# A change to a kernel

A Trainium2 kernel in raw Bass. Each change is traced through the code before it is run; then its result is given, and at the end why.

## The inputs

From the reference program:

~~~python
D_MODEL = 1024
BATCH = 1
SEQ = 256
DEPTH = 1
EPS = 1e-6
HG_HEADS = 8
HG_KDIM = 128
HG_VDIM = 128
HG_CHUNK = 64
HG_WIDTH_K = HG_HEADS * HG_KDIM
HG_WIDTH_V = HG_HEADS * HG_VDIM
MLA_HEADS = 8
MLA_Q_RANK = 384
MLA_KV_RANK = 256
MLA_NOPE = 128
MLA_ROPE = 64
MLA_VDIM = 128
MLA_QK_DIM = MLA_NOPE + MLA_ROPE
ROPE_THETA = 10000.0
Q_BLOCK = 128
N_BRANCH = 2
IN_SPLITS = (HG_WIDTH_K, HG_WIDTH_K, HG_WIDTH_V, HG_WIDTH_V, MLA_Q_RANK, MLA_KV_RANK, MLA_ROPE, D_MODEL, D_MODEL)
IN_COLS = sum(IN_SPLITS)
N_GROUPS = 8
EXPERTS_PER_GROUP = 8
N_EXPERTS = N_GROUPS * EXPERTS_PER_GROUP
TOP_K_IN_GROUP = 2
EXPERT_FF = 512
MOE_BLOCK = 128
HEAD_DIM = 64
MOBA_HEADS = 8
MOBA_BLOCK = 256
MOBA_TOPK = 3
MOBA_Q_CHUNK = 8
DSA_HEADS = 8
DSA_TOPK = 256
DSA_Q_CHUNK = 16
IDX_HEADS = 8
IDX_DIM = 64
MEM_LEN = 256
X_HEADS = 4
X_HEAD_DIM = 128
RMS_EPS = 1e-6
N_BRANCH_2 = 3
MOBA_W = MOBA_HEADS * HEAD_DIM
DSA_W = DSA_HEADS * HEAD_DIM
X_W = X_HEADS * X_HEAD_DIM
NEG_INF = -jnp.inf
def setup_inputs(seed=0):
    out = dict(first_inputs(seed))
    for name, value in second_inputs(seed + 1).items():
        if name != "x":
            out[name + "_2"] = value
    return out
def setup_inputs(seed=0):
    import zlib
    import numpy as np
    out = dict(_drawn_inputs(seed))
    spreads = {}
    factors = {'hg_out_norm_w': 3.606,
     'mla_q_norm_w': 8.0,
     'mla_kv_norm_w': 6.854,
     'router_group_b': 3.869,
     'router_expert_b': 8.0,
     'g_in_2': 5.936,
     'b_merge_2': 8.0,
     'g_mem_2': 8.0}
    for name, (base, spread) in spreads.items():
        noise = np.random.default_rng([zlib.crc32(name.encode()), seed]).standard_normal(out[name].shape)
        drawn = base * np.exp(spread * noise) if base else spread * noise
        out[name] = __import__('jax').numpy.asarray(drawn.astype(out[name].dtype))
    for name, factor in factors.items():
        out[name] = (out[name] * factor).astype(out[name].dtype)
    return out
~~~

## The kernel

This version passes the check below. Parts that the changes do not touch are left out, as marked.

~~~python
from contextlib import ExitStack
import numpy as np
import concourse.bass as bass
from concourse import mybir
F32 = mybir.dt.float32
F32R = mybir.dt.float32r
I32 = mybir.dt.int32
U32 = mybir.dt.uint32
ALU = mybir.AluOpType
ACT = mybir.ActivationFunctionType
AX = mybir.AxisListType
P = 128
S = 256
NT = S // P
D = 1024
KC = D // P
EPS = 1e-6
NEG = -1e30
USED = -3e38
SLOTS = 4
SLOT = 4096
HH = 8
XH = 4
HG_SCALE = 128 ** -0.5
MLA_Q, MLA_KV, MLA_ROPE = 384, 256, 64
MLA_SCALE = 192 ** -0.5
NG, NE_G, FF = 8, 8, 512
NEXP = NG * NE_G
CAP = 32
EG = 4
GROUPS = NEXP // EG
SEL = 128
TOPK = 64
LEVELS = [1, 2, 4, 8, 16, 32, 64]
C_ID, C_EPS, C_VEC, C_CAUS, C_LEV = 0, 128, 136, 336, 464
C_TRI = C_LEV + 128 * (len(LEVELS) + 1)
C_ONE, C_IOTA, C_IOTA8, C_INVF, C_COS, C_SIN, C_REV8 = (C_TRI + x for x in (128, 256, 288, 296, 328, 392, 456))
NCONST = C_REV8 + 8
# ... lines 39 to 55 left out
    half = 32
# ... lines 57 to 77 left out
def units_2():
    u = [("iq", 4096), ("ikw", 4608), ("dq", 2048), ("dv", 3072), ("dk", 2560), ("mv", 1024), ("mq", 0),
         ("dg", 3584), ("mk", 512), ("mg", 1536)]
    u = [(n, "w_in_2", c, 72 if n == "ikw" else 512, 8) for n, c in u]
    u += [("xq", "w_in_2", 4680, 512, 8), ("xg", "w_in_2", 5192, 512, 8)]
    u += [(f"gl{i}", "w_in_2", 5704 + 512 * i, 512, 8) for i in range(6)]
    u += [("um", "w_up_moba_2", 0, 1024, 4), ("ud", "w_up_dsa_2", 0, 1024, 4), ("ux", "w_up_cross_2", 0, 1024, 4)]
    u += [(f"w2{i}", "w_out_2", 512 * i, 512, 8) for i in range(2)]
    return u
UNITS_1, UNITS_2 = units_1(), units_2()
UNITS_MEM = [("xk", "w_mem_kv_2", 0, 512, 8), ("xva", "w_mem_kv_2", 512, 256, 8), ("xvb", "w_mem_kv_2", 768, 256, 8)]
CAUSAL = [(0, 0, 8, 1), (1, 0, 4, 2), (1, 4, 4, 2)]
CROSS = [(0, 0, 4, 2), (1, 0, 4, 2)]
CHUNKS = [("mla", c) for c in CAUSAL] + [("dsa", c) for c in CAUSAL] + [("moba", c) for c in CAUSAL] + \
         [("cross", c) for c in CROSS]
def slots(kind, nh):
    return list(range(nh)) if kind == "cross" else [*range(0, nh, 2), *range(1, nh, 2)]
def level_blocks(n):
    if n < 6:
        return [(32 * j, 32 * j, 32) for j in range(4)]
    if n == 6:
        return [(64 * j, 64 * j + 32, 32) for j in range(2)]
    return [(32 * j, 64, 64) for j in range(2)]
def in_pairs(kind, nh):
    at = list(enumerate(slots(kind, nh)))
    return at if kind == "cross" else [at[i + n] for i in range(nh // 2) for n in (0, nh // 2)]
def index_at(i, nk):
    return i % 2, (i // 2) * nk
def plan():
    p = []
    def proj(*names):
        p.extend(("proj", n, "P") for n in names)
    def soft(g):
        p.extend([("scores", g, "A"), ("soft", g, "")])
# ... lines 112 to 219 left out
PLAN = plan()
USE, FULL_AT = {}, {}
def count_uses():
    n = dict.fromkeys(("P0", "P1", "A", "B"), 0)
    turn = 0
    for name, arg, regions in PLAN:
        use = {}
        for r in regions:
            if r == "P":
                r, turn = f"P{turn}", 1 - turn
            n[r] += 1
            use[r] = n[r]
        USE[name, arg] = use
count_uses()
SEQ = {g: n for n, g in enumerate(arg for name, arg, _ in PLAN if name == "scores")}
AT = {n: g for g, n in SEQ.items()}
STEP_UNIT = {f"uq{i}{c}": f"uq{i}" for i in range(2) for c in "np"}
STEP_UNIT |= {n: "ukv" for n in ("kn0", "kn1", "vm0", "vm1")}
STEP_UNIT |= {f"u{c}{i}": f"u{c}" for c in "mdx" for i in range(2)}
LAST = {"uq0": "uq0p", "uq1": "uq1p", "ukv": "vm1", "um": "um1", "ud": "ud1", "ux": "ux1"}
CHUNKS_G = [("w1", 0), ("w1", 1), ("w3", 0), ("w3", 1), ("w2", 0), ("w2", 1)]
NC_G = len(CHUNKS_G)
PAIRS = GROUPS // 2
def build(nc, ins, out):
    with ExitStack() as ctx:
        def sb(name, shape, dt=F32):
            return ctx.enter_context(nc.sbuf_tensor(name, shape, dt))
        def sem(name):
            return ctx.enter_context(nc.semaphore(name))
        ring = sb("ring", [P, SLOTS, SLOT])
        X = sb("X", [P, NT, D])
        consts = sb("consts_sb", [P, NCONST])
        arena = sb("arena", [P, 14 * 2048])
        small = sb("small", [P, 512])
# ... lines 254 to 261 left out
        def area(a, *shape, off=0):
            n = int(np.prod(shape))
            ap = arena[:, a * 2048 + off:a * 2048 + off + n]
            if len(shape) == 1:
                return ap
            names = "abcd"[:len(shape)]
            kw = {names[i]: shape[i] for i in range(len(shape))}
            return ap.rearrange(f"p ({' '.join(names)}) -> p {' '.join(names)}", **kw)
# ... lines 270 to 273 left out
        GA, GB, GH = area(9, KC, S), area(10, KC, S), area(11, NT, D)
        C = area(13, NT, 704)
# ... lines 276 to 295 left out
        L = area(12, NT, 72)
        lrow = area(12, NT, 8, off=256)
        PAD = NEXP + EG
# ... lines 299 to 303 left out
        xm, xo = area(0, NT, D), area(5, NT, D)
        xT_mid, junk, junk2 = area(10, KC, S), area(12, NT, D), area(2, NT, D)
# ... lines 306 to 321 left out
        gl = [area(0, KC, S), area(1, KC, S), area(2, KC, S)]
        wrow, wrow_f = consts[:, C_LEV:C_TRI], area(8, D, off=1024)
        ps = {"P0": ctx.enter_context(nc.psum_tensor("psP0", [P, 1024], F32)),
              "P1": ctx.enter_context(nc.psum_tensor("psP1", [P, 1024], F32)),
              "A": ctx.enter_context(nc.psum_tensor("psA", [P, 1024], F32)),
              "B": ctx.enter_context(nc.psum_tensor("psB", [P, 1024], F32))}
# ... lines 328 to 330 left out
        full = {r: sem(f"full_{r}") for r in ps}
# ... lines 332 to 361 left out
        sel_ready, pos_step = sem("sel_ready"), sem("pos_step")
        selW_ready, selT_full, selT_copied = sem("selW_ready"), sem("selT_full"), sem("selT_copied")
        gathered, xs_ready = sem("gathered"), sem("xs_ready")
        gate_read, hid_ready, turned, hidT_ready = sem("gate_read"), sem("hid_ready"), sem("turned"), sem("hidT_ready")
        no_rows = sem("no_rows")
        y_copied, scattered, added = sem("y_copied"), sem("scattered"), sem("added")
        o_summed, index_added = sem("o_summed"), sem("index_added")
        weighed, mid_squares, mid_roots = sem("weighed"), sem("mid_squares"), sem("mid_roots")
        mid_ready = sem("mid_ready")
        ONE_UP = {"act": (gate_read, selT_copied, y_copied), "dve": (hid_ready, pos_step)}
        def one_up(e, name):
            for s in ONE_UP[name]:
                e.sem_inc(s, 1)
        stored = sem("stored")
        w2_tile, x_done, x_squared, x_rooted, x_out = (sem(n) for n in ("w2_tile", "x_done", "x_squared", "x_rooted", "x_out"))
        final_sums = sem("final_sums")
        block = ctx.enter_context(nc.Block())
        def wait_full(e, key, region=None):
            for r, n in USE[key].items():
                if region in (None, r):
                    e.wait_ge(full[r], n)
        def wait_empty(e, key, region=None):
            for r, n in USE[key].items():
                if region in (None, r):
                    e.wait_ge(empty[r], n)
        def region_of(key):
            return list(USE[key])[0]
        def may_fill(e, key, region=None):
            for r, n in USE[key].items():
                if region in (None, r) and n > 1:
                    e.wait_ge(empty[r], n - 1)
        def bc(ap, shape, axis):
            return ap.unsqueeze(axis).broadcast_to(shape)
        unit_at = {}
        for lands, units in ((landed, UNITS_1), (landed2, UNITS_2)):
            for n, u in enumerate(units):
                unit_at[u[0]] = (n % SLOTS, lands[n % SLOTS], 16 * (n // SLOTS + 1), u)
        def unit_ap(name):
            slot, _, _, (_, _, _, cols, kc) = unit_at[name]
            return ring[:, slot, 0:kc * cols].rearrange("p (k n) -> p k n", k=kc)
        def wait_unit(e, name):
            e.wait_ge(unit_at[name][1], unit_at[name][2])
        def chunk_stats(g):
            base = 64 + 24 * (SEQ[g] % 2)
            return [small[:, base + 8 * i:base + 8 * i + CHUNKS[g][1][2]] for i in range(3)]
        def chunk_of(c):
            return held[c % 4], chunk_in[c % 4]
        SCATTER = [(0, 0, 0), (0, 1, 512), (1, 0, 0), (1, 1, 512)]
# ... lines 410 to 412 left out
            def gather():
                for k in range(KC):
                    for t in range(NT):
                        mm = pe.matmul(zA[:, k * P:(k + 1) * P], xnf[:, t, k * P:(k + 1) * P],
                                       selA[:, t].rearrange("p j c -> p (j c)"), start=(t == 0), stop=(t == NT - 1))
                    if k % 4 == 3:
                        mm.then_inc(gathered, 1)
            def wait_chunk(pair, c):
                pe.wait_ge(chunk_in[c % 4], pair * 48 + 16 * (c // 4 + 1))
            def up(pair, c, z, x, half):
                wait_chunk(pair, c)
                for k in range(4):
                    for j in range(EG):
                        mm = pe.matmul(z[j * CAP:(j + 1) * CAP, :], x[:, 4 * half + k, j * CAP:(j + 1) * CAP],
                                       held[c % 4][:, k // 2, j, (k % 2) * 512:(k % 2 + 1) * 512],
                                       start=(half == 0 and k == 0), stop=(half == 1 and k == 3))
                mm.then_inc(used, 1)
# ... lines 430 to 444 left out
            def scatter(parts):
                for n in parts:
                    t, half, c = SCATTER[n]
                    pe.matmul(zA[:, c:c + 512], selTs[:, t * P:(t + 1) * P],
                              ysb[:, half * 512:(half + 1) * 512], start=True, stop=True).then_inc(scattered, 1)
# ... lines 450 to 457 left out
            def memory_keys(o):
                pe.wait_ge(xk_copied, o) if o else pe.wait_ge(xk_in, 16)
                for k in range(KC):
                    mm = pe.matmul(ps["B"][:, 768:1024], wxk[:, k, o * P:(o + 1) * P], memT[:, k, :],
                                   start=(k == 0), stop=(k == KC - 1))
                mm.then_inc(xk_made, 1)
            def memory_values(t):
                pe.wait_ge(xv_copied, t) if t else pe.wait_ge(xvb_in, 16)
                for k in range(KC):
                    mm = pe.matmul(ps["B"][:, 768:1024], memT[:, k, t * P:(t + 1) * P], wxvb[:, k],
                                   start=(k == 0), stop=(k == KC - 1))
                mm.then_inc(xv_made, 1)
# ... lines 470 to 522 left out
            def scatter_last(n):
                t, half, _ = SCATTER[n]
                pe.wait_ge(y_copied, last * 2 + half)
                pe.matmul(ps["AB"[t]][:, half * 512:half * 512 + 512], selTs[:, t * P:(t + 1) * P],
                          ysb[:, half * 512:(half + 1) * 512], start=True, stop=True).then_inc(scattered, 1)
            def turn_rows(n):
                t, half, _ = SCATTER[n]
                pe.wait_ge(added, last * 4 + (n + 1))
                for i in range(4 * half, 4 * half + 4):
                    tr = pe.transpose(ps["AB"[t]][:, i * P:(i + 1) * P], X[:, t, i * P:(i + 1) * P], ident)
                tr.then_inc(full["AB"[t]] if half else raw_half, 1)
# ... lines 534 to 546 left out
            def keys_copy(o):
                act.wait_ge(xk_made, o + 1)
                act.activation(xkT[:, o, :], ps["B"][:, 768:1024], ACT.Copy).then_inc(xk_copied, 1)
            def values_copy(t):
                act.wait_ge(xv_made, t + 1)
                act.activation(xvb[:, t, :], ps["B"][:, 768:1024], ACT.Copy).then_inc(xv_copied, 1)
# ... lines 553 to 589 left out
            def first_of(row, top, one):
                link(dve.tensor_reduce(top, row, AX.X, ALU.max))
                for t in range(NT):
                    x = dve.scalar_tensor_tensor(out=place[:, t, :], in0=row[:, t, :], scalar=top[:, t:t + 1], in1=rev8,
                                                 op0=ALU.is_equal, op1=ALU.mult)
                link(x)
                link(dve.tensor_reduce(first, place, AX.X, ALU.max))
                link(tt(one, rev2, bc(first, [P, NT, 8], 2), ALU.is_equal))
# ... lines 598 to 638 left out
        def select(dve, tt, columns):
            iota = consts[:, C_IOTA:C_IOTA + CAP].unsqueeze(1).unsqueeze(1).broadcast_to([P, NT, EG, CAP])
            p4 = pos[:, :, columns].unsqueeze(3).broadcast_to([P, NT, EG, CAP])
            tt(selA, iota, p4, ALU.is_equal).then_inc(sel_ready, 1)
# ... lines 643 to 646 left out
            def rows(it, x):
                for h in range(2):
                    dve.wait_ge(gathered, it * 2 + (h + 1))
                    tt(x[:, 4 * h:4 * h + 4, :], ps["A"][:, 512 * h:512 * h + 512].rearrange("p (k n) -> p k n", k=4),
                       bc(vec[:, V_FFN + 4 * h:V_FFN + 4 * h + 4], [P, 4, SEL], 2), ALU.mult).then_inc(xs_ready, 1)
            def add(it, *parts):
                for n in parts:
                    t, half, c = SCATTER[n]
                    dve.wait_ge(scattered, it * 4 + (n + 1))
                    dst = X[:, t, half * 512:(half + 1) * 512]
                    tt(dst, dst, ps["A"][:, c:c + 512], ALU.add).then_inc(added, 1)
# ... lines 658 to 680 left out
            def add_last(n):
                t, half, _ = SCATTER[n]
                dve.wait_ge(scattered, last * 4 + (n + 1))
                dst = X[:, t, half * 512:(half + 1) * 512]
                tt(dst, dst, ps["AB"[t]][:, half * 512:half * 512 + 512], ALU.add).then_inc(added, 1)
            def rows_copy(t):
                r = "AB"[t]
                wait_full(dve, ("norm", "mid"), r)
                tt(xT_mid[:, 4:KC, t * P:(t + 1) * P], ps[r][:, 512:1024].rearrange("p (k n) -> p k n", k=4),
                   bc(vec[:, V_MID + 4:V_MID + KC], [P, 4, P], 2), ALU.mult).then_inc(empty[r], 1)
# ... lines 691 to 701 left out
        def _(sp):
# ... lines 703 to 710 left out
            def load(units, n):
                name, tensor, c0, cols, kc = units[n]
                if n >= SLOTS:
                    prev = units[n - SLOTS][0]
                    key = ("proj", LAST.get(prev, prev))
                    r = region_of(key)
                    sp.wait_ge(full[r], USE[key][r])
                slot, land, _, _ = unit_at[name]
                dst = ring[:, slot, 0:kc * cols].rearrange("p (k n) -> p k n", k=kc)
                src = ins[f"u_{name}"].rearrange("p (k n) -> p k n", k=kc)
                sp.dma_start(dst, src).then_inc(land, 16)
# ... lines 722 to 731 left out
            sp.dma_start(wxk, ins["u_xk"].rearrange("p (k n) -> p k n", k=KC)).then_inc(xk_in, 16)
            wait_full(sp, ("scores", 2))
            sp.dma_start(wxvb, ins["u_xvb"].rearrange("p (k n) -> p k n", k=KC)).then_inc(xvb_in, 16)
            wait_full(sp, ("proj", "wb1"))
# ... lines 736 to 754 left out
            with sp.Fori(1, PAIRS) as q:
                pair_loads(0, q, False)
            sp.wait_ge(rounds_ready, 1)
            rounds = sp.value_load(ints[0:1, 2:3], min_val=0, max_val=S // CAP - 1) + 1
            with sp.If(rounds > 1):
                with sp.Fori(1, rounds) as r:
                    with sp.Fori(0, PAIRS) as q:
                        pair_loads(r, q, False)
            for n in range(len(UNITS_2)):
                if n < SLOTS:
                    sp.wait_ge(used, rounds * (GROUPS * NC_G) - (2 if n < 2 else 1))
                if UNITS_2[n][0] == "um":
                    sp.wait_ge(index_added, 6)
                    sp.dma_start(wrow_f, ins["g_final_2"].unsqueeze(0).broadcast_to([P, D])).then_inc(row_in, 16)
                load(UNITS_2, n)
            for n, (t, half) in enumerate(((0, 0), (0, 1), (1, 0), (1, 1))):
                part = slice(512 * half, 512 * half + 512)
                sp.wait_ge(x_out, n + 1)
                sp.dma_start(out[0, t * P:(t + 1) * P, part], xo[:, t, part]).then_inc(stored, 16)
            sp.wait_ge(stored, 64)
        @block.gpsimd
        def _(pool):
            pool.wait_ge(rounds_ready, 1)
            wait_full(pool, ("proj", "xva"))
            pool.memset(selTs, 0.0)
            pool.memset(ysb, 0.0).then_inc(no_rows, 1)
        @block.tensor
        def _(pe):
            def transposes(key, src_of, region, n, done=True):
                may_fill(pe, key, region)
                for i in range(n):
                    mm = pe.transpose(ps[region][:, i * P:(i + 1) * P], src_of(i), ident)
                mm.then_inc(full[region], 1)
            begun = {}
            def proj(key, name, lhs_of, rhs_of, kc, outs):
# ... lines 790 to 800 left out
                if stop_at == len(dsts) * kc:
                    mm.then_inc(full[r], 1)
            def rows_out(cols):
                return lambda z: [z[:, t * 512:t * 512 + cols] for t in range(NT)]
            def feats_out(z):
                return [z[:, c * S:(c + 1) * S] for c in range(4)]
            def feature_major(key, name, src, kc=8, c0=0, stride=P):
                w = unit_ap(STEP_UNIT.get(name, name))
                proj(key, name, lambda o, k: w[:, k, c0 + o * stride:c0 + o * stride + P],
                     lambda o, k: src[:, k, :], kc, feats_out)
            def token_major(key, name, src, kc=8, w=None, cols=512):
                w = unit_ap(name) if w is None else w
                proj(key, name, lambda o, k: src[:, k, o * P:(o + 1) * P],
                     lambda o, k: w[:, k], kc, rows_out(cols))
# ... lines 815 to 818 left out
            for name, arg, _ in PLAN:
# ... lines 820 to 829 left out
                elif name == "root_row":
# ... lines 831 to 834 left out
                    for t in range(NT):
                        mm = pe.matmul(ps[r][:, t * P:(t + 1) * P], row_of, diag[:, t, :], start=True, stop=True)
                    mm.then_inc(full[r], 1)
                elif name == "xT":
                    pass
                elif name == "proj" and arg == "wo1":
# ... lines 841 to 849 left out
                    for k in range(KC):
                        mm = pe.matmul(z[:, 512:1024], Y[:, k, P:S], w[:, k], start=(k == 0), stop=(k == KC - 1))
                        if k == 3:
                            pe.wait_ge(x_sum, 1)
                            may_fill(pe, ("xT", 1), "A")
                            for i in range(4, KC):
                                tr = pe.transpose(ps["A"][:, i * P:(i + 1) * P], X[:, 0, i * P:(i + 1) * P], ident)
                            tr.then_inc(full["A"], 1)
                    mm.then_inc(full[region_of(key)], 1)
                elif name == "proj" and arg == "rt":
# ... lines 860 to 862 left out
                    def logits(t):
                        for k in range(KC):
                            mm = pe.matmul(z[:, t * 512:t * 512 + 72], hT[:, k, t * P:(t + 1) * P], rtw[:, k],
                                           start=(k == 0), stop=(k == KC - 1))
                        return mm
# ... lines 868 to 872 left out
                    for i in range(4, KC):
                        tr = pe.transpose(ps["B"][:, i * P:(i + 1) * P], X[:, 1, i * P:(i + 1) * P], ident)
                    tr.then_inc(full["B"], 1)
                    wait_empty(pe, ("xT", 2))
                    logits(1).then_inc(full[region_of(key)], 1)
                elif name == "proj":
                    unit = STEP_UNIT.get(arg, arg)
# ... lines 880 to 887 left out
                        def columns_of(o, k):
                            if o == 0:
                                pe.wait_ge(xT_scaled, k + 1)
                            return xT_raw[:, k, :]
# ... lines 892 to 921 left out
                    elif arg == "wo0":
                        wait_empty(pe, ("proj", "wb1" if upto is None else "wb0"))
                        token_major(key, arg, Y)
                    elif arg in ("iq", "dq", "dk", "dv", "mq", "mk", "mv"):
                        if arg == "iq" and upto:
                            pe.wait_ge(raw_copied, upto // 8 + upto // 12)
                            wait_empty(pe, ("norm", "mid"), "A" if upto == 8 else "B")
                        if arg == "dq":
                            wait_empty(pe, ("root_row", "mid"))
                        token_major(key, arg, xT_mid if arg == "iq" else hT)
                    elif arg == "ikw":
                        token_major(key, arg, xT_mid, cols=72)
                    elif arg in ("xq", "mg", "dg", "xg") or arg[:2] == "gl":
                        feature_major(key, arg, hT)
                    elif arg == "xva":
                        wait_empty(pe, ("norm", "mem"))
                        token_major(key, arg, memT, w=wxva, cols=256)
                    elif arg[0] == "u":
                        kind = {"m": "mg", "d": "dg", "x": "xg"}[arg[1]]
                        last = {"m": 8, "d": 5, "x": 10}[arg[1]]
                        if arg[2] == "0":
                            wait_empty(pe, ("pv", last))
                        feature_major(key, arg, sg[kind], kc=4, c0=512 * int(arg[2]))
                    elif arg in ("w20", "w21"):
                        wait_empty(pe, ("proj", "ux0" if upto == 4 else "ux1"))
                        token_major(key, arg, gl[0])
                elif name == "level":
                    n = arg
                    if n:
                        pe.wait_ge(hg_ready, n + 1)
                    else:
                        pe.wait_ge(hg_ready, 1)
                    q, k = (lq, lk) if n else (hq, hk)
                    if n <= len(LEVELS):
                        for t, r in enumerate("AB"):
                            may_fill(pe, key, r)
                            for h in range(HH):
                                for row, col, width in level_blocks(n):
                                    mm = pe.matmul(ps[r][row:row + 32, h * P + col:h * P + col + width],
                                                   k[:, h, t * P + row:t * P + row + 32],
                                                   q[:, h, t * P + col:t * P + col + width], start=True, stop=True)
                            mm.then_inc(full[r], 1)
                    else:
                        may_fill(pe, key)
                        for h in range(HH):
                            mm = pe.matmul(ps["A"][:, h * P:(h + 1) * P], k[:, h, 0:P], q[:, h, P:S],
                                           start=True, stop=True)
                        mm.then_inc(full["A"], 1)
                elif name == "cnorm":
                    pe.wait_ge(normed, 2)
                    for t, r in enumerate("AB"):
                        transposes(key, lambda i, t=t: C[:, t, i * P:(i + 1) * P], r, 5)
                elif name == "hg_out":
# ... lines 975 to 978 left out
                    for t, r in enumerate("AB"):
                        may_fill(pe, key, r)
                        for h in range(HH):
# ... lines 982 to 984 left out
                            mm = pe.matmul(dst, hattn[:, t, h, :], hv[:, t, h * P:(h + 1) * P], start=(t == 0), stop=True)
                        mm.then_inc(full[r], 1)
                elif name == "hg_outT":
                    pe.wait_ge(o_done, 1)
                    for t, r in enumerate("AB"):
                        transposes(key, lambda i, t=t: hgo[:, t, i * P:(i + 1) * P], r, 8)
                elif name == "qkpT":
                    pe.wait_ge(roped, 3)
                    for t, r in enumerate("AB"):
                        may_fill(pe, key, r)
                        for i in range(4):
                            pe.transpose(ps[r][:, i * P:(i + 1) * P], qpe[:, t, i * P:(i + 1) * P], ident)
                        pe.transpose(ps[r][:, 4 * P:5 * P], kpe2[:, t, :], ident).then_inc(full[r], 1)
                elif name == "ropeT":
                    pe.wait_ge(roped, {"iq": 4, "ik": 5, "dq": 6, "dk": 7, "mq": 8, "mk": 9}[arg])
# ... lines 1000 to 1004 left out
                elif name == "index":
# ... lines 1006 to 1011 left out
                    for i in range(nh):
# ... lines 1013 to 1016 left out
                        mm = pe.matmul(ps[r][:, at:at + nk], qkT["iq"][lo:lo + 64, h // 2, t * P:(t + 1) * P],
                                       ikT[lo:lo + 64, 0:nk], start=True, stop=True)
                    mm.then_inc(full[r], 1)
                elif name == "scores":
                    kind, (t, h0, nh, nb) = CHUNKS[arg]
# ... lines 1022 to 1097 left out
        def _(act):
            n_seq = [0]
            def link(i):
                n_seq[0] += 1
                i.then_inc(act_seq, 1)
                act.wait_ge(act_seq, n_seq[0])
            act.dma_start(ints[:, 0:2], ins["places"][:, :]).then_inc(pos_in, 16)
            def square_sums(src, junk, n, col, width):
                for t in range(NT):
                    i = act.activation(junk(t), src(t), ACT.Square, accum_out=small[:, col + t:col + t + 1])
                    if t == NT - 1:
                        link(i)
                act.activation(small[:, col + 2:col + 4], small[:, col:col + 2], ACT.Sqrt, bias=eps,
                               scale=1.0 / width).then_inc(roots, 1)
            def evac_copy(key, dst, region=None, view=None, func=ACT.Copy, **kw):
                r = region or region_of(key)
                act.wait_ge(full[r], USE[key][r])
                act.activation(dst, view(ps[r]), func, **kw).then_inc(empty[r], 1)
            four = lambda z: z[:, :].rearrange("p (c n) -> p c n", c=4)
            rows = lambda z: z[:, :].rearrange("p (t n) -> p t n", t=2)
            for name, arg, _ in PLAN:
# ... lines 1119 to 1224 left out
                elif name == "cnorm":
# ... lines 1226 to 1232 left out
                    act.activation(small[:, 44:46], small[:, 40:42], ACT.Sqrt, bias=eps, scale=1.0 / MLA_Q)
                    act.activation(small[:, 46:48], small[:, 42:44], ACT.Sqrt, bias=eps, scale=1.0 / MLA_KV).then_inc(roots, 1)
                    act.wait_ge(angles, 1)
                    act.activation(rope1[:, :, 0:32], rope1[:, :, 32:64], ACT.Sin).then_inc(sines, 1)
                elif name == "hg_out":
                    for t, r in enumerate("AB"):
                        act.wait_ge(full[r], USE[key][r])
                        act.activation(hgsq[:, t, :], ps[r][:, :], ACT.Square).then_inc(o_sq, 1)
                    act.wait_ge(o_summed, 1)
                    act.activation(small[:, 144:160], small[:, 128:144], ACT.Sqrt, bias=eps, scale=1.0 / P).then_inc(roots, 1)
                elif name == "qkpT":
                    for t, r in enumerate("AB"):
                        act.wait_ge(full[r], USE[key][r])
                        link(act.activation(qpeT[:, :, t * P:(t + 1) * P],
                                            ps[r][:, 0:512].rearrange("p (c n) -> p c n", c=4), ACT.Copy))
                        act.activation(kpeT[:, t * P:(t + 1) * P], ps[r][:, 512:640], ACT.Copy).then_inc(empty[r], 1)
                elif name == "ropeT":
                    for t, r in enumerate("AB"):
                        act.wait_ge(full[r], USE[key][r])
                        if arg == "ik":
                            act.activation(ikT[:, t * P:(t + 1) * P], ps[r][:, 0:P], ACT.Copy).then_inc(empty[r], 1)
                        else:
                            act.activation(qkT[arg][:, :, t * P:(t + 1) * P],
                                           ps[r][:, 0:512].rearrange("p (c n) -> p c n", c=4), ACT.Copy).then_inc(empty[r], 1)
                elif name == "index":
                    if arg >= 2:
# ... lines 1259 to 1281 left out
                        x = act.activation(xnf[:, t, :], X[:, t, :], ACT.Copy, scale=small[:, 10 + t:11 + t])
                    x.then_inc(tokens_ready, 1)
                    act.wait_ge(rt_max, 1)
                    for t in range(NT):
                        x = act.activation(lrow[:, t, :], L[:, t, 0:8], ACT.Exp, bias=small[:, 206 + t:207 + t],
                                           accum_out=small[:, 210 + t:211 + t])
                    x.then_inc(rt_exp, 1)
                    act.wait_ge(rt_max2, 1)
                    act.activation(small[:, 218:220], small[:, 216:218], ACT.Exp).then_inc(rt_exp2, 1)
                elif name == "moe":
                    rounds = moe_scalar(act)
                elif name == "final":
                    t = arg
                    if t == 0:
                        act.activation(small[:, 236:237], eps, ACT.Sqrt)
                    for half in range(2):
                        act.wait_ge(x_done, 2 * t + half + 1)
                        x = act.activation(xo[:, t, 512 * half:512 * half + 512], X[:, t, 512 * half:512 * half + 512], ACT.Square,
                                           accum_out=small[:, 48 + 2 * t + half:49 + 2 * t + half])
                    x.then_inc(x_squared, 1)
                    act.wait_ge(final_sums, t + 1)
                    act.activation(small[:, 54 + t:55 + t], small[:, 52 + t:53 + t], ACT.Sqrt, bias=eps, scale=1.0 / D).then_inc(x_rooted, 1)
        @block.vector
        def _(dve):
            n_seq = [0]
            def link(i):
                n_seq[0] += 1
                i.then_inc(dve_seq, 1)
                dve.wait_ge(dve_seq, n_seq[0])
            def tt(o, a, b, op):
                return dve.tensor_tensor(o, a, b, op)
            n_roots = [0]
            def inverse_root(col, n=2):
                n_roots[0] += 1
                dve.wait_ge(roots, n_roots[0])
                link(dve.reciprocal(small[:, col:col + n], small[:, col:col + n]))
            four = lambda z: z[:, :].rearrange("p (c n) -> p c n", c=4)
            rows = lambda z: z[:, :].rearrange("p (t n) -> p t n", t=2)
            def into_T(key, dst, wcol):
                for t, r in enumerate("AB"):
                    dve.wait_ge(full[r], USE[key][r])
                    tt(dst[:, :, t * P:(t + 1) * P], ps[r][:, :].rearrange("p (k n) -> p k n", k=KC),
                       bc(vec[:, wcol:wcol + KC], [P, KC, P], 2), ALU.mult).then_inc(empty[r], 1)
# ... lines 1325 to 1350 left out
            def blocks(ap, b):
                return ap.rearrange("p h (n b) -> p (h n) b", b=2 * b)
            n_roped = [0]
            def signal_roped(i):
                n_roped[0] += 1
                i.then_inc(roped, 1)
                dve.wait_ge(roped, n_roped[0])
            for name, arg, _ in PLAN:
# ... lines 1359 to 1448 left out
                elif name == "proj":
# ... lines 1450 to 1476 left out
                        signal_roped(x)
                    elif arg in ("wa0", "wa1"):
                        i = int(arg[2])
                        wait_full(dve, key)
                        tt(Y[:, 4 * i:4 * i + 4, :], four(ps[r]), GA[:, 4 * i:4 * i + 4, :], ALU.mult).then_inc(empty[r], 1)
                    elif arg in ("wb0", "wb1"):
                        i = int(arg[2])
                        wait_full(dve, key)
                        link(tt(GB[:, 4 * i:4 * i + 4, :], four(ps[r]), GB[:, 4 * i:4 * i + 4, :], ALU.mult))
                        tt(Y[:, 4 * i:4 * i + 4, :], Y[:, 4 * i:4 * i + 4, :], GB[:, 4 * i:4 * i + 4, :], ALU.add).then_inc(empty[r], 1)
                    elif arg == "wo1":
                        dve.wait_ge(wo_half, 1)
                        tt(X[:, 0, 512:D], ps[r][:, 0:512], X[:, 0, 512:D], ALU.add).then_inc(x_sum, 1)
                        wait_full(dve, key)
                        tt(X[:, 1, 512:D], ps[r][:, 512:1024], X[:, 1, 512:D], ALU.add).then_inc(empty[r], 1)
                    elif arg in ("w20", "w21"):
                        i = int(arg[2])
                        wait_full(dve, key)
                        part = X[:, 1, 512 * i:512 * i + 512]
                        tt(part, ps[r][:, 512:1024], part, ALU.add).then_inc(x_done, 1)
                    elif arg in ("wo0",):
                        i = int(arg[2])
                        wait_full(dve, key)
                        x = tt(X[:, :, 512 * i:512 * i + 512], rows(ps[r]), X[:, :, 512 * i:512 * i + 512], ALU.add)
                        x.then_inc(empty[r], 1)
                    elif arg == "rt":
                        wait_full(dve, key)
                        for t in range(NT):
                            x = dve.scalar_tensor_tensor(out=L[:, t, :], in0=ps[r][:, t * 512:t * 512 + 72], scalar=small[:, 10 + t:11 + t],
                                                         in1=rbias, op0=ALU.mult, op1=ALU.add)
                        x.then_inc(empty[r], 1)
                        wait_empty(dve, key)
                    elif arg == "ikw":
                        wait_full(dve, key)
                        z = rows(ps[r])
                        for t in range(NT):
# ... lines 1513 to 1522 left out
                    elif arg[0] == "u" and arg[1] in "mdx":
# ... lines 1524 to 1527 left out
                        if g == 0:
                            for n in (0, 1):
                                wait_empty(dve, ("proj", f"gl{n}"))
                            tt(gl[0][:, part, :], four(ps[r]), gl[0][:, part, :], ALU.mult).then_inc(empty[r], 1)
                        else:
                            wait_empty(dve, ("proj", f"gl{2 * g + i}"))
                            link(tt(gl[g][:, part, :], four(ps[r]), gl[g][:, part, :], ALU.mult))
                            tt(gl[0][:, part, :], gl[0][:, part, :], gl[g][:, part, :], ALU.add).then_inc(empty[r], 1)
                elif name == "level":
                    n = arg
                    if n == 0:
                        link(dve.memset(hattn[:, :, :, :], 0.0))
                    if n <= len(LEVELS):
                        mask = bc(consts[:, C_LEV + P * n:C_LEV + P * (n + 1)].bitcast(I32), [P, HH, P], 1)
                        for t, r in enumerate("AB"):
                            dve.wait_ge(full[r], USE[key][r])
                            dve.copy_predicated(hattn[:, t, :, :], mask,
                                                ps[r][:, :].rearrange("p (h n) -> p h n", h=HH)).then_inc(empty[r], 1)
                    else:
                        wait_full(dve, key)
                        dve.tensor_copy(hattn[:, 2, :, :], ps["A"][:, :].rearrange("p (h n) -> p h n", h=HH)).then_inc(empty["A"], 1)
# ... lines 1549 to 1562 left out
                elif name == "cnorm":
# ... lines 1564 to 1568 left out
                    for t, r in enumerate("AB"):
                        dve.wait_ge(full[r], USE[key][r])
                        tt(cT[:, :, t * P:(t + 1) * P], ps[r][:, 0:640].rearrange("p (k n) -> p k n", k=5),
                           bc(vec[:, V_QN:V_QN + 5], [P, 5, P], 2), ALU.mult).then_inc(empty[r], 1)
# ... lines 1573 to 1623 left out
                elif name == "soft":
# ... lines 1625 to 1632 left out
                    if SEQ[g] >= 2:
                        wait_full(dve, ("probsT", AT[SEQ[g] - 2]))
                    wait_full(dve, ("scores", g))
                    if g == 0:
                        wait_full(dve, ("hg_out", 0))
# ... lines 1638 to 1647 left out
                    x.then_inc(empty["A"], 1)
                    dve.wait_ge(empty["A"], USE["scores", g]["A"])
                    link(dve.tensor_reduce(rsum, s3, AX.X, ALU.max))
                    dve.tensor_scalar(nmax, rsum, -1.0, None, ALU.mult).then_inc(sm_max, 1)
# ... lines 1652 to 1660 left out
                elif name == "pv":
# ... lines 1662 to 1673 left out
                    else:
# ... lines 1675 to 1677 left out
                        tt(gate[:, c0:c0 + n, tsl], ps["B"][:, 0:n * P].rearrange("p (h n) -> p h n", h=n),
                           gate[:, c0:c0 + n, tsl], ALU.mult).then_inc(empty["B"], 1)
                elif name == "xT":
                    if arg == 0:
                        dve.wait_ge(rt_in, 32)
                        tt(rtw, rtw, bc(vec[:, V_FFN:V_FFN + KC], [P, KC, 72], 2), ALU.mult).then_inc(rt_scaled, 1)
                    elif arg == 2:
# ... lines 1685 to 1689 left out
                        dve.wait_ge(roots, n_roots[0])
                        dve.reciprocal(small[:, 10:12], small[:, 10:12]).then_inc(ffn_sums, 1)
                        dve.wait_ge(ffn_sums, 2)
                elif name == "rank":
                    route(dve, link, tt)
                elif name == "moe":
                    rounds = experts(dve, link, tt)
                elif name == "final":
                    t = arg
                    if t == 0:
                        for i in range(2):
                            dve.wait_ge(w2_tile, i + 1)
                            part = X[:, 0, 512 * i:512 * i + 512]
                            tt(part, ps[region_of(("proj", f"w2{i}"))][:, 0:512], part, ALU.add).then_inc(x_done, 1)
                        dve.wait_ge(row_in, 32)
                    dve.wait_ge(x_squared, t + 1)
                    tt(small[:, 52 + t:53 + t], small[:, 48 + 2 * t:49 + 2 * t], small[:, 49 + 2 * t:50 + 2 * t], ALU.add).then_inc(final_sums, 1)
                    dve.wait_ge(x_rooted, t + 1)
                    link(dve.reciprocal(small[:, 56 + t:57 + t], small[:, 54 + t:55 + t]))
                    for half in range(2):
                        part = slice(512 * half, 512 * half + 512)
                        dve.scalar_tensor_tensor(out=xo[:, t, part], in0=X[:, t, part], scalar=small[:, 56 + t:57 + t],
                                                 in1=wrow_f[:, part], op0=ALU.mult, op1=ALU.mult).then_inc(x_out, 1)
_AS_THEY_ARE = ["x", "mem_2", "router_group_w", "router_expert_w", "final_norm_w", "g_final_2"]
def laid_out(inputs):
    given = {name: np.ascontiguousarray(inputs[name]) for name in _AS_THEY_ARE}
    for name, tensor, c0, cols, kc in UNITS_1 + UNITS_2 + UNITS_MEM:
        if tensor != "router":
            w = np.asarray(inputs[tensor])[0][:, c0:c0 + cols]
            given[f"u_{name}"] = np.ascontiguousarray(w.reshape(kc, P, cols).transpose(1, 0, 2)).reshape(P, kc * cols)
    columns = np.zeros((P, 200), np.float32)
    def put(at, v, k):
        columns[:, at:at + k] = np.asarray(v).reshape(k, P).T
    put(V_ATT, inputs["attn_norm_w"][0], 8)
    put(V_FFN, inputs["ffn_norm_w"][0], 8)
# ... lines 1725 to 1741 left out
    for c, (which, half) in enumerate(CHUNKS_G):
# ... lines 1743 to 1748 left out
def kernel(**inputs):
    import concourse.bacc as bacc
    from concourse.bass_utils import run_bass_kernel_spmd
    nc = bacc.Bacc("TRN2", target_bir_lowering=False, num_devices=1, dynamic_dma_scratch_size=512)
    arrays, ins = {}, {}
    for name, a in laid_out(inputs).items():
        arrays[f"in_{name}"] = a
        ins[name] = nc.dram_tensor(f"in_{name}", a.shape, mybir.dt.from_np(a.dtype), kind="ExternalInput").ap()
    out = nc.dram_tensor("out_0", (1, S, D), F32, kind="ExternalOutput").ap()
    build(nc, ins, out)
    r = run_bass_kernel_spmd(nc, [arrays], core_ids=[0])
    return r.results[0]["out_0"]
~~~

## The check

Each version is built for the chip and then run in the instruction-level simulator with its race detector on. The run must end, and the outputs must be finite and agree with the reference within bounds. A version can fail by a data race, a semaphore race, a deadlock, NaN or inf, wrong values, a read of memory that it has not written, or a refusal by the build. The simulator fills memory that was never written with NaN and refuses most reads of bytes that still belong to an earlier tile.

## Change 1, to the kernel above

~~~diff
--- before.py
+++ after.py
@@ -374,6 +374,7 @@
                 e.sem_inc(s, 1)
         stored = sem("stored")
         w2_tile, x_done, x_squared, x_rooted, x_out = (sem(n) for n in ("w2_tile", "x_done", "x_squared", "x_rooted", "x_out"))
+        w2_part, x_weighed, x_inverse, x_scaled = (sem(n) for n in ("w2_part", "x_weighed", "x_inverse", "x_scaled"))
         final_sums = sem("final_sums")
         block = ctx.enter_context(nc.Block())
         def wait_full(e, key, region=None):
@@ -767,7 +768,7 @@
                     sp.wait_ge(index_added, 6)
                     sp.dma_start(wrow_f, ins["g_final_2"].unsqueeze(0).broadcast_to([P, D])).then_inc(row_in, 16)
                 load(UNITS_2, n)
-            for n, (t, half) in enumerate(((0, 0), (0, 1), (1, 0), (1, 1))):
+            for n, (t, half) in enumerate(((0, 0), (0, 1), (1, 1))):
                 part = slice(512 * half, 512 * half + 512)
                 sp.wait_ge(x_out, n + 1)
                 sp.dma_start(out[0, t * P:(t + 1) * P, part], xo[:, t, part]).then_inc(stored, 16)
@@ -944,7 +945,16 @@
                         feature_major(key, arg, sg[kind], kc=4, c0=512 * int(arg[2]))
                     elif arg in ("w20", "w21"):
                         wait_empty(pe, ("proj", "ux0" if upto == 4 else "ux1"))
-                        token_major(key, arg, gl[0])
+                        if arg == "w21" and upto is None:
+                            w = unit_ap(arg)
+                            wait_empty(pe, ("scores", 10))
+                            for c, z in ((0, ps["A"][:, 0:256]), (256, ps[region_of(key)][:, 512:768])):
+                                for k in range(KC):
+                                    mm = pe.matmul(z, gl[0][:, k, P:S], w[:, k, c:c + 256],
+                                                   start=(k == 0), stop=(k == KC - 1))
+                                mm.then_inc(w2_part if c == 0 else full[region_of(key)], 1)
+                        else:
+                            token_major(key, arg, gl[0])
                 elif name == "level":
                     n = arg
                     if n:
@@ -1294,13 +1304,19 @@
                     t = arg
                     if t == 0:
                         act.activation(small[:, 236:237], eps, ACT.Sqrt)
-                    for half in range(2):
-                        act.wait_ge(x_done, 2 * t + half + 1)
-                        x = act.activation(xo[:, t, 512 * half:512 * half + 512], X[:, t, 512 * half:512 * half + 512], ACT.Square,
-                                           accum_out=small[:, 48 + 2 * t + half:49 + 2 * t + half])
+                    for n, (c0, c1) in enumerate(((0, 512), (512, D)) if t == 0 else ((0, 512), (512, 768), (768, D))):
+                        act.wait_ge(x_done, 2 * t + n + 1)
+                        x = act.activation((xo if t == 0 else junk2)[:, t, c0:c1], X[:, t, c0:c1], ACT.Square,
+                                           accum_out=small[:, 48 + 10 * t + n:49 + 10 * t + n])
                     x.then_inc(x_squared, 1)
                     act.wait_ge(final_sums, t + 1)
                     act.activation(small[:, 54 + t:55 + t], small[:, 52 + t:53 + t], ACT.Sqrt, bias=eps, scale=1.0 / D).then_inc(x_rooted, 1)
+                    if t == 1:
+                        act.wait_ge(x_weighed, 1)
+                        act.wait_ge(x_inverse, 2)
+                        act.activation(xo[:, 1, 0:512], xo[:, 1, 0:512], ACT.Copy, scale=small[:, 57:58]).then_inc(x_scaled, 1)
+                        act.wait_ge(x_scaled, 1)
+                        act.dma_start(out[0, P:S, 0:512], xo[:, 1, 0:512]).then_inc(stored, 16)
         @block.vector
         def _(dve):
             n_seq = [0]
@@ -1489,11 +1505,19 @@
                         tt(X[:, 0, 512:D], ps[r][:, 0:512], X[:, 0, 512:D], ALU.add).then_inc(x_sum, 1)
                         wait_full(dve, key)
                         tt(X[:, 1, 512:D], ps[r][:, 512:1024], X[:, 1, 512:D], ALU.add).then_inc(empty[r], 1)
-                    elif arg in ("w20", "w21"):
-                        i = int(arg[2])
+                    elif arg == "w20":
                         wait_full(dve, key)
-                        part = X[:, 1, 512 * i:512 * i + 512]
+                        r = region_of(key)
+                        part = X[:, 1, 0:512]
                         tt(part, ps[r][:, 512:1024], part, ALU.add).then_inc(x_done, 1)
+                        dve.wait_ge(x_done, 3)
+                        tt(xo[:, 1, 0:512], part, wrow_f[:, 0:512], ALU.mult).then_inc(x_weighed, 1)
+                    elif arg == "w21":
+                        r = region_of(key)
+                        for c, z in ((0, ps["A"][:, 0:256]), (256, ps[r][:, 512:768])):
+                            dve.wait_ge(w2_part, 1) if c == 0 else wait_full(dve, key)
+                            part = X[:, 1, 512 + c:768 + c]
+                            tt(part, z, part, ALU.add).then_inc(x_done, 1)
                     elif arg in ("wo0",):
                         i = int(arg[2])
                         wait_full(dve, key)
@@ -1703,10 +1727,12 @@
                             tt(part, ps[region_of(("proj", f"w2{i}"))][:, 0:512], part, ALU.add).then_inc(x_done, 1)
                         dve.wait_ge(row_in, 32)
                     dve.wait_ge(x_squared, t + 1)
-                    tt(small[:, 52 + t:53 + t], small[:, 48 + 2 * t:49 + 2 * t], small[:, 49 + 2 * t:50 + 2 * t], ALU.add).then_inc(final_sums, 1)
+                    n = 2 + t
+                    dve.tensor_reduce(small[:, 52 + t:53 + t], small[:, 48 + 10 * t:48 + 10 * t + n], AX.X, ALU.add).then_inc(final_sums, 1)
                     dve.wait_ge(x_rooted, t + 1)
-                    link(dve.reciprocal(small[:, 56 + t:57 + t], small[:, 54 + t:55 + t]))
-                    for half in range(2):
+                    dve.reciprocal(small[:, 56 + t:57 + t], small[:, 54 + t:55 + t]).then_inc(x_inverse, 1)
+                    dve.wait_ge(x_inverse, t + 1)
+                    for half in range(t, 2):
                         part = slice(512 * half, 512 * half + 512)
                         dve.scalar_tensor_tensor(out=xo[:, t, part], in0=X[:, t, part], scalar=small[:, 56 + t:57 + t],
                                                  in1=wrow_f[:, part], op0=ALU.mult, op1=ALU.mult).then_inc(x_out, 1)
~~~

### Trace

1. The hunks, in order.
 - Semaphores: four new ones, `w2_part, x_weighed, x_inverse, x_scaled`.
 - SP: the store loop has three entries, (0,0), (0,1), (1,1); `stored` is still waited at 64.
 - PE: the last part of `w21` (token tile 1) becomes two 256-column groups, in `ps["A"][:, 0:256]` and `ps[region][:, 512:768]`.
 - ACT: `final` squares two pieces for t=0 into `xo` and three for t=1 into `junk2`, with sums in `small` 48, 49 and 58 to 60; it also scales and stores `xo[:, 1, 0:512]`.
 - DVE, projections: `w20` also writes `xo[:, 1, 0:512]`, and `w21` adds two pieces.
 - DVE, final: `tensor_reduce`, `x_inverse` in place of `link`, and `range(t, 2)`.

2. PE, `w21`. The old call resumed the projection through `begun`; the new branch computes only rows `P:S`, k from 0 to 7. Is token tile 0 of `w21` finished elsewhere? `final` 0 on DVE waits `w2_tile` up to 2 before reading `ps[...][:, 0:512]` of both units. The guard is `arg == "w21" and upto is None`, and the line above separates `upto == 4` from the rest, so partial calls exist and still go through `token_major`. Their exact stops and the `w2_tile` increment are in the left-out parts of `plan` and `proj`. The printed lines agree with a partial call that completes tile 0; nothing printed contradicts it. The same partial call would wait for the weight unit, so the branch reads landed weights.

3. Shapes. `gl[0][:, k, P:S]` is [128, 128], `w[:, k, c:c + 256]` is [128, 256], and each output is [128, 256] fp32, 1 KiB within one bank. `ps["A"][:, 0:256]` lies in A's first bank; 512:768 starts at byte 2048, the region's second bank. Each group has `start` at k=0 and `stop` at k=7. The Trainium skill says a first matmul clears its whole bank's written-bits, and the two groups are in different banks. Legal and separate.

4. Is A free when PE writes it? The last softmax reads of A end with `x.then_inc(empty["A"], 1)`, followed by DVE's own wait for that count. PE waits `("scores", 10)` and also the `ux1` release. `ux1` on PE follows the cross, DSA and MoBA `pv` releases through `ux0`, `ud0` and `um0`. Were chunk 10 not the last one in `SEQ`, DVE reaches the `ux1` product after its earlier softmax waits, so the `ux1` release covers them. The count is monotone and is met by DVE without anything from `w21`, so no cycle arises.

5. DVE reading against PE writing. DVE reads A's first bank after `w2_part` ≥ 1, while PE writes the second bank of a P region. `final` 0 reads the first bank of that region, also apart. DVE reads 512:768 only after `wait_full(dve, key)`, and `full[region]` still gets exactly one increment. No bank is shared at the same time.

6. `x_done`. `final` 0 on DVE raises it to 1 and 2, the two `t == 0` lines. `w20` raises it to 3, then `w21` to 4 and 5. This order is needed by ACT's old waits 1, 2 for t=0 and 3, 4 for t=1 as well. New ACT waits: t=0 takes 1, 2; t=1 takes 3 for 0:512, 4 for 512:768, 5 for 768:1024. DVE writes those columns at `512 + c:768 + c` for c = 0, 256. Every wait matches its piece. DVE's `wait_ge(x_done, 3)` orders its own read of `part` after its own write.

7. Who may still use `xo[:, 1, 0:512]` when DVE writes it in `w20`? ACT's t=0 junk went to `xo[:, 0]`, and its t=1 junk has moved to `junk2`. The old ACT write there came after `x_done` 3; the new one follows `wait_full` for `w20` and the same increment. `wrow_f` has landed, because `final` 0 waited `row_in` 32 earlier on DVE. This closes.

8. Does `junk2` still hold live data? `junk2` is area 2, the same bytes as `gl[2]`; row 1 is elements 1024 to 2047, which is `gl[2][:, 4:8, :]`. Its last reader is the DVE add into `gl[0]` for the second x half, which increments `empty` of `ux1`. PE waits on that before it finishes `w20`; DVE waits on `w20`'s full before raising `x_done` to 3; ACT writes only after 3. A full chain orders the write. Nothing reads the junk afterwards.

9. The sums. For t=0 the expression gives 48, 49; for t=1, 58, 59, 60. Columns 52 to 57 hold sum, root and inverse for both tiles, and `chunk_stats` begins at 64, so nothing printed overlaps. `tensor_reduce` reads [P, 2] at 48:50 and [P, 3] at 58:61, all written, after `x_squared` t+1, and writes one fp32 column, 52 or 53. The reduction is along the free axis, as the Trainium skill requires for VectorE. ACT waits `final_sums` t+1 before the root. Values equal the former pairwise sums up to rounding.

10. Removing `link`. The reciprocal increments `x_inverse`, and DVE waits t+1 before using column 56+t as a scalar. The Trainium skill warns that such a `[P,1]` scalar read back on DVE is stale without a semaphore; the wait is present. ACT waits 2, which only t=1's reciprocal can supply after t=0's. Column 57 is therefore ready for the ACT scale.

11. ACT tail. `x_weighed` 1 orders DVE's write of `xo[:, 1, 0:512]` before the in-place Copy; a Copy with a per-partition scale is already used for `xnf`. The product X·g·inverse equals the old one. `x_scaled` is waited before `act.dma_start`, so the DMA reads finished bytes. DVE's last write goes to columns 512:1024 of that row: disjoint.

12. Could DVE and ACT wait on each other at t=1? ACT needs `x_done` 5, then raises `x_squared` 2; DVE reduces, ACT takes the root, DVE inverts, ACT scales. No DVE wait depends on the ACT scale. No cycle.

13. Stores. `x_out` reaches 2 in `final` 0, and `range(1, 2)` adds one to make 3; SP waits 1, 2, 3 with (1, 1) third. `stored` gets 48 from SP and 16 from ACT. SP waits only for 64, the whole total, so no partial mix can satisfy it. The four destinations tile `out` without overlap.

14. Four semaphores are added to the printed names, against the 256 on the core, of which some are reserved; some declarations are left out. No SBUF or PSUM tensor is added.

15. Weighing. The riskiest new access is PE's write into `ps["A"]`, closed by `wait_empty(pe, ("scores", 10))` with the `ux1` wait. Next is ACT's write over `gl[2]`, closed by the chain in step 8. The remaining doubt is the unseen partial call for `w21`; the printed guard favours it. No fault was found, so a pass is forecast.

Verdict before the run: it passes the check (chance of passing: 83 in 100).

### Result

The version passed the check. It also gave the right result on a Trainium2 chip.

## Why change 1 passed

A near version failed with a data race:

~~~text
PsumBankConflict: PSUM bank conflict (core 0): DVE READ(psP1) and the earlier PE WRITE(psP1) both use PSUM bank 3, partitions 0-31, and nothing orders them: the earlier instruction is PE instruction #4101 and engine DVE is only synchronized with PE instructions through #4093.
Prior Instruction I-3913 :  PE Matmult out=[dt.float32@psP1_set+768:[[1024, 128], [1, 256]]] in=[dt.float32@ring_set+12032:[[16384, 128], [1, 256]], dt.float32@arena_set+1920:[[28672, 128], [1, 128]]] start_tensor_calc=False stop_tensor_calc=True tile_size=(128, 128) tile_position=(0, 0)  update:S[full_P1]++1
[cut]
~~~

From that version to this one:

~~~diff
--- before.py
+++ after.py
@@ -947,8 +947,9 @@
                         wait_empty(pe, ("proj", "ux0" if upto == 4 else "ux1"))
                         if arg == "w21" and upto is None:
-                            z, w = ps[region_of(key)], unit_ap(arg)
-                            for c in (0, 256):
+                            w = unit_ap(arg)
+                            wait_empty(pe, ("scores", 10))
+                            for c, z in ((0, ps["A"][:, 0:256]), (256, ps[region_of(key)][:, 512:768])):
                                 for k in range(KC):
-                                    mm = pe.matmul(z[:, 512 + c:768 + c], gl[0][:, k, P:S], w[:, k, c:c + 256],
+                                    mm = pe.matmul(z, gl[0][:, k, P:S], w[:, k, c:c + 256],
                                                    start=(k == 0), stop=(k == KC - 1))
                                 mm.then_inc(w2_part if c == 0 else full[region_of(key)], 1)
@@ -1514,8 +1515,8 @@
                     elif arg == "w21":
                         r = region_of(key)
-                        for c in (0, 256):
+                        for c, z in ((0, ps["A"][:, 0:256]), (256, ps[r][:, 512:768])):
                             dve.wait_ge(w2_part, 1) if c == 0 else wait_full(dve, key)
                             part = X[:, 1, 512 + c:768 + c]
-                            tt(part, ps[r][:, 512 + c:768 + c], part, ALU.add).then_inc(x_done, 1)
+                            tt(part, z, part, ALU.add).then_inc(x_done, 1)
                     elif arg in ("wo0",):
                         i = int(arg[2])
~~~

The easiest break is the split of `w21`: DVE may start on the first 256 columns, released by `w2_part`, while PE still runs the second group of eight matmuls. This holds because the groups go to different banks: `ps["A"][:, 0:256]` and `ps[region_of(key)][:, 512:768]`, the latter starting at byte 2048 of its region. DVE reads the second piece only after `wait_full(dve, key)`. Filling A is ordered by `wait_empty(pe, ("scores", 10))`.

The near version put both groups in `z[:, 512 + c:768 + c]`, that is columns 512:768 and 768:1024 of the region, which share one 2 KiB bank. The message names bank 3 of psP1, a PE write at `psP1_set+768` with `S[full_P1]++1`, and a DVE read synchronized through #4093 against #4101. The eight instructions #4094 to #4101 match the second group of KC = 8. The DVE read fits `tt(part, ps[r][:, 512 + c:768 + c], part, ALU.add)` at c = 0, since at c = 256 `wait_full(dve, key)` would have synchronized DVE through #4101; its columns are not printed.

The deciding rule is in the message and on the PSUM page: two engines must be ordered per bank and quadrant, and disjoint columns still collide. Moving one group to A removes the shared bank. The near version on a chip: not run.

The trace in hindsight. The forecast was right. Step 5 decided it: the DVE read of A's first bank runs beside PE writes in the second bank of a P region; step 3 had placed the banks. Recounted: `x_done` 1 to 5, `stored` 48 + 16 = 64, row 1 of `junk2` equal to `gl[2][:, 4:8, :]`, sums at 48, 49 and 58 to 60.

Step 2 rested on left-out parts of `plan` and `proj` for the partial `w21` call, its landed weights and `w2_tile`; step 4 leaned on the left-out order of `PLAN`. The pass settles these for the run made. That no unseen line conflicts over columns 58 to 60 of `small` is supported by the result, not by print.

To carry over. When a PSUM result is split so that VectorE can evacuate one part while TensorE still writes the next, check that the parts lie in different banks (or quadrants), not merely in different columns, and that the borrowed bank is waited empty.
